# Residual stack of mixer, expert, feed-forward and attention blocks on 256 tokens

A Trainium2 kernel in Tile, and a series of changes to it. Each change is traced through the code, then its result is given.

One residual tile `x`, `[128, NC, T]` in F32, passes through a mixing front, a top-k expert block, feed-forward blocks, a recurrent block and a differential attention block. Most weights stream by DMA into `raw` slabs and are split into F32R high and low parts, so that several matmuls per product on TensorE keep nearly fp32 accuracy. Results land in PSUM banks that `bank()` hands out by kind, and VectorE and ScalarE read them back out. In `peer`, four `acc` banks accumulate over the whole `v_pair` loop, while `wh`, `wl` and `G` tiles rotate beside them. The framework orders the engines by the recorded accesses to each tile, and a tile waits for a free slot of its tag at its first write.

## The inputs

The reference program's inputs, by name, type and shape:

~~~text
x: float32 [1, 256, 1024]
c: float32 [1, 1024]
w_mod: float32 [1, 1024, 6144]
b_mod: float32 [1, 6144]
norm1_g: float32 [1, 1024]
w_in: float32 [1, 1024, 5648]
b_f: float32 [1, 16]
w_pool: float32 [1, 4, 128, 256]
pool_scale: float32 [1, 1024]
w_out: float32 [1, 1024, 1024]
norm2_g: float32 [1, 1024]
peer_w_query: float32 [1, 1024, 2048]
peer_sub_keys: float32 [1, 8, 2, 128, 128]
peer_u: float32 [1, 16384, 1024]
peer_v: float32 [1, 16384, 1024]
final_g: float32 [1024]
ffn_norm_2: float32 [2, 2, 1024]
ffn_w_in_2: float32 [2, 2, 1024, 5632]
ffn_w_out_2: float32 [2, 2, 2816, 1024]
mix_norm_2: float32 [2, 1024]
rwkv_mu_2: float32 [1, 6, 1024]
rwkv_w_rkv_2: float32 [1, 3, 1024, 1024]
rwkv_w0_2: float32 [1, 1024]
rwkv_w1_2: float32 [1, 1024, 64]
rwkv_w2_2: float32 [1, 64, 1024]
rwkv_a0_2: float32 [1, 1024]
rwkv_a1_2: float32 [1, 1024, 64]
rwkv_a2_2: float32 [1, 64, 1024]
rwkv_g1_2: float32 [1, 1024, 160]
rwkv_g2_2: float32 [1, 160, 1024]
rwkv_k_k_2: float32 [1, 1024]
rwkv_k_a_2: float32 [1, 1024]
rwkv_r_k_2: float32 [1, 16, 64]
rwkv_ln_g_2: float32 [1, 1024]
rwkv_ln_b_2: float32 [1, 1024]
rwkv_w_o_2: float32 [1, 1024, 1024]
kv_norm_2: float32 [1024]
w_kv_2: float32 [1024, 2048]
k_norm_2: float32 [64]
diff_w_q_2: float32 [1, 1024, 1024]
diff_q_norm_2: float32 [1, 64]
diff_lambda_2: float32 [1, 4, 64]
diff_subln_2: float32 [1, 128]
diff_w_o_2: float32 [1, 1024, 1024]
~~~

## The kernel

This version passes the check below. Parts that the changes do not touch are left out, as marked.

~~~python
from contextlib import ExitStack
import numpy as np
import concourse.bass as bass
import concourse.tile as tile
from concourse import mybir
F32 = mybir.dt.float32
F32R = mybir.dt.float32r
BF16 = mybir.dt.bfloat16
F16 = mybir.dt.float16
U32 = mybir.dt.uint32
AF = mybir.ActivationFunctionType
ALU = mybir.AluOpType
AX = mybir.AxisListType
PSUM = bass.MemoryType.PSUM
T = 256
RAW = 5
BANKS = {"g": (0, 1, 2), "s": (3, 4, 5), "n": (6, 7)}
PEER_BANKS = {"g": (0, 1), "t": (2, 7), "s": (3, 4, 5, 6)}
KKB = 1
D = 1024
NC = D // 128
NF = 2816
KF = NF // 128
def chained(*gens):
    for g in gens:
        yield from g
def weave(*gens):
    live = list(gens)
    while live:
        live = [g for g in live if next(g, live) is not live]
class Builder:
    def __init__(self, tc, ctx, a):
        self.tc, self.nc, self.ctx, self.a = tc, tc.nc, ctx, a
        self.uid = 0
        self.turn, self.banks = {}, BANKS
        self.const = ctx.enter_context(tc.tile_pool(name="const", bufs=1))
        self.slabs = ctx.enter_context(tc.tile_pool(name="slabs", bufs=1))
        self.ps = ctx.enter_context(tc.tile_pool(name="ps", bufs=1, space=PSUM))
        self.small = ctx.enter_context(tc.tile_pool(name="small", bufs=1))
        self.xpool = ctx.enter_context(tc.tile_pool(name="xres", bufs=1))
    def nm(self, s):
        self.uid += 1
        return f"{s}_{self.uid}"
    def bank(self, kind="g"):
        n = self.turn[kind] = self.turn.get(kind, -1) + 1
        i = self.banks[kind][n % len(self.banks[kind])]
        return self.ps.tile([128, 512], F32, tag=f"b{i}", name=self.nm(f"bk{i}"))
    def load_const(self, name, eng=None):
        src = self.a[name]
        t = self.const.tile(list(src.shape), F32, name="c_" + name)
        (eng or self.nc.scalar).dma_start(t, src)
        return t
    def setup(self):
        nc = self.nc
        self.vec = self.load_const("vecs")
        self.ones2 = self.const.tile([128, T], F32, name="ones")
        self.ones = self.ones2[:, :128]
        nc.vector.memset(self.ones2, 1.0)
        self.one_col = self.const.tile([128, 1], F32, name="one_col")
# ... lines 60 to 63 left out
        self.identb = self.const.tile([128, 128], BF16, name="identb")
        self.maskb = self.const.tile([128, 128], BF16, name="maskb")
        nc.vector.tensor_copy(self.identb, self.ident)
        nc.vector.tensor_copy(self.maskb, mask)
    def v(self, name, c):
        return self.vec[:, VEC[name], c:c + 1]
    def slab(self, src, n=1024, lo_eng=None):
        nc = self.nc
        raw = self.slabs.tile([128, 1024], F32, tag="raw", bufs=RAW, name=self.nm("raw"))
        hi = self.slabs.tile([128, 1024], F32R, tag="whi", bufs=2, name=self.nm("whi"))
        lo = self.slabs.tile([128, 1024], F32R, tag="wlo", bufs=2, name=self.nm("wlo"))
# ... lines 75 to 77 left out
        return hi, lo
    def mm3(self, out, slab, k0, kn, m, xh, xl, first, last):
        nc = self.nc
        hi, lo = slab
# ... lines 82 to 86 left out
        for i in range(kn):
            nc.tensor.matmul(out, l[:, i], xh[k0 + i], start=False, stop=last and i == kn - 1)
    def split(self, hi, lo, src):
        self.nc.scalar.activation(hi, src, AF.Copy)
        self.nc.vector.tensor_tensor(lo, src, hi, op=ALU.subtract)
    def lnexp(self, after):
        with self.tc.issue_after(after.ins):
            return self.nc.scalar.preload_act_table_set("natural_log_exp_and_others")
    def rstd_from(self, pool, ps, n, eps, tag="rs", bufs=2):
        v = pool.tile([128, T], F32, tag=tag + "v", bufs=bufs, name=self.nm("rv"))
        s = pool.tile([128, T], F32, tag=tag + "s", bufs=bufs, name=self.nm("rq"))
        self.nc.vector.tensor_scalar(v, ps, -0.5 / n, -0.5 * eps, op0=ALU.mult, op1=ALU.add)
        return self.rsqrt(v, s)
    def rsqrt(self, v, s):
        nc = self.nc
        nc.scalar.activation(s, v, AF.Ln, scale=-2.0)
        nc.scalar.activation(s, s, AF.Exp, scale=-0.5)
        nc.vector.tensor_tensor(v, v, s, op=ALU.mult)
        nc.vector.tensor_tensor(v, v, s, op=ALU.mult)
        nc.vector.scalar_tensor_tensor(s, v, 1.5, s, op0=ALU.add, op1=ALU.mult)
        return s
    def sumsq(self, pool, x, tag="sq", bufs=3):
        nc = self.nc
        ps = self.bank("s")
        for c in range(NC):
            sq = pool.tile([128, T], F32, tag=tag, bufs=bufs, name=self.nm("sq"))
            last = nc.scalar.activation(sq, x[:, c], AF.Square)
            nc.tensor.matmul(ps[:, :T], self.ones, sq, start=c == 0, stop=c == NC - 1)
        self.lnexp(last)
        return ps[:, :T]
    def xsplit(self, pool, x, gname):
        nc = self.nc
        hs, ls = [], []
        for c in range(NC):
            h = pool.tile([128, T], F32R, tag=f"xh{c}", name=self.nm("xh"))
            l = pool.tile([128, T], F32R, tag=f"xl{c}", name=self.nm("xl"))
            g = self.v(gname, c)
            nc.scalar.activation(h, x[:, c], AF.Copy, scale=g)
            nc.vector.scalar_tensor_tensor(l, x[:, c], g, h, op0=ALU.mult, op1=ALU.subtract)
            hs.append(h)
            ls.append(l)
        return hs, ls
    def ffn(self, x, i, rstd=None):
        nc, tc = self.nc, self.tc
        with tc.tile_pool(name=f"ffn{i}", bufs=1) as pool:
            xh, xl = self.xsplit(pool, x, f"ffn_norm{i}")
            if rstd is None:
                rstd = self.rstd_from(pool, self.sumsq(pool, x), D, 1e-6)
            rb = rstd[:, None, :].to_broadcast([128, 2, T])
            hh, hl = [], []
            w_in, w_out = self.a[f"ffn_in{i}"], self.a[f"ffn_out{i}"]
            for j in range(KF // 2):
                banks = []
                for gu in range(2):
                    bk = self.bank("g")
                    for e in range(2):
                        s = self.slab(w_in[gu * KF + 2 * j + e])
                        self.mm3(bk[:, e * T:(e + 1) * T], s, 0, NC, 128, xh, xl, True, True)
                    banks.append(bk[:, :].rearrange("p (e t) -> p e t", e=2))
                g = pool.tile([128, 2, T], F32, tag="g", bufs=3, name=self.nm("g"))
                u = pool.tile([128, 2, T], F32, tag="u", bufs=3, name=self.nm("u"))
                nc.vector.tensor_tensor(g, banks[0], rb, op=ALU.mult)
                nc.scalar.activation(g, g, AF.Silu)
                nc.vector.tensor_tensor(u, banks[1], rb, op=ALU.mult)
                nc.vector.tensor_tensor(u, u, g, op=ALU.mult)
                h = pool.tile([128, 2, T], F32R, tag=f"hh{j}", name=self.nm("hh"))
                l = pool.tile([128, 2, T], F32R, tag=f"hl{j}", name=self.nm("hl"))
                self.split(h, l, u)
                hh += [h[:, 0], h[:, 1]]
                hl += [l[:, 0], l[:, 1]]
            xn = x
            for mp in range(NC // 2):
                bk = self.bank("g")
                for e in range(2):
                    m = 2 * mp + e
                    o = bk[:, e * T:(e + 1) * T]
                    for k0 in range(0, KF, 8):
                        kn = min(8, KF - k0)
                        s = self.slab(w_out[m, :, k0:k0 + kn].rearrange("p k m -> p (k m)"), kn * 128)
                        self.mm3(o, s, k0, kn, 128, hh, hl, k0 == 0, k0 + kn == KF)
                b2 = bk[:, :].rearrange("p (e t) -> p e t", e=2)
                nc.vector.scalar_tensor_tensor(xn[:, 2 * mp:2 * mp + 2], b2, 0.5, x[:, 2 * mp:2 * mp + 2],
                                               op0=ALU.mult, op1=ALU.add)
        return xn
    def new_x(self):
        return self.xpool.tile([128, NC, T], F32, tag="x", bufs=1, name=self.nm("x"))
    def mod_block(self, e):
        nc = self.nc
        raw = self.slabs.tile([128, 1024], F32, tag="raw", bufs=RAW, name=self.nm("rawm"))
        nc.sync.dma_start(raw, self.a["w_mod"][e])
        nc.vector.tensor_tensor_reduce(out=raw, in0=raw, in1=self.cb, op0=ALU.mult, op1=ALU.add, scale=1.0,
                                       scalar=0.0, accum_out=self.mod[:, e:e + 1])
    def mod_bias(self, w, gname=None, c0=0, n=NC):
        nc = self.nc
        m = self.mod[:, w * NC + c0:w * NC + c0 + n]
        nc.vector.tensor_tensor(m, m, self.vec[:, VEC["b_mod0"] + w, c0:c0 + n], op=ALU.add)
        if gname:
            nc.vector.scalar_tensor_tensor(m, m, 1.0, self.vec[:, VEC[gname], c0:c0 + n], op0=ALU.add, op1=ALU.mult)
    def modulated(self, pool, x, rstd, wsc, wsh, keep=False):
        nc = self.nc
        hs, ls = [], []
        for c in range(NC):
            t = pool.tile([128, T], F32, tag="mt", bufs=4, name=self.nm("mt"))
            h = pool.tile([128, T], F32R, tag=f"xh{c}", name=self.nm("xh"))
            l = pool.tile([128, T], F32R, tag=f"xl{c}", name=self.nm("xl"))
            sc, sh = (self.mod[:, w * NC + c:w * NC + c + 1] for w in (wsc, wsh))
            nc.vector.tensor_tensor(t, x[:, c], rstd, op=ALU.mult)
            nc.scalar.activation(h, t, AF.Identity, scale=sc, bias=sh)
            nc.scalar.activation(t, t, AF.Identity, scale=sc, bias=sh)
            nc.gpsimd.tensor_tensor(l, t, h, op=ALU.subtract)
            hs.append(h)
            ls.append(l)
        return hs, ls
    def fm_pair(self, src, b, xh, xl, lo_eng=None):
        bk = self.bank("g")
        for e in range(2):
            self.mm3(bk[:, e * T:(e + 1) * T], self.slab(src[b + e], lo_eng=lo_eng), 0, NC, 128, xh, xl, True, True)
        return bk[:, :].rearrange("p (e t) -> p e t", e=2)
    def tm_block(self, src, b, xh, xl):
        nc = self.nc
        bk = self.bank("g")
        for half in range(2):
# ... lines 209 to 211 left out
            for tt in range(2):
                o = bk[:, tt * 256:(tt + 1) * 256]
                for i in range(4):
                    k = half * 4 + i
                    xht, xlt = xh[k][:, tt * 128:(tt + 1) * 128], xl[k][:, tt * 128:(tt + 1) * 128]
                    nc.tensor.matmul(o, xht, h[:, i], start=k == 0 and tt == 0, stop=False)
                    nc.tensor.matmul(o, xlt, h[:, i], start=False, stop=False)
                    nc.tensor.matmul(o, xht, l[:, i], start=False, stop=k == 7 and tt == 1)
        return bk[:, :].rearrange("p (e t) -> p e t", e=2)
    def softmax_rows(self, pool, bk, n, w, rec_tag):
        nc = self.nc
        mx = pool.tile([128, 4], F32, tag="mx", bufs=4, name=self.nm("mx"))
        sm = pool.tile([128, 4], F32, tag="sm", bufs=4, name=self.nm("sm"))
        P = pool.tile([128, 2 * w], F32, tag="P" + rec_tag, bufs=2, name=self.nm("P"))
# ... lines 226 to 232 left out
    def front(self, x):
        nc, tc, a = self.nc, self.tc, self.a
        self.mod = self.small.tile([128, 6 * NC], F32, name="mod")
        with tc.tile_pool(name="front", bufs=1) as pool:
            self.cb = pool.tile([128, D], F32, name="cb")
            nc.scalar.dma_start(self.cb, a["c"].to_broadcast([128, D]))
            wpool = pool.tile([128, 4, 256], F32, name="wpool")
            icnt = pool.tile([128, 4, T], F32, name="icnt")
            fcon = pool.tile([128, 7 + 16], F32, name="fcon")
# ... lines 242 to 261 left out
            def mod(n):
                for _ in range(n):
                    next(mods, None)
            def pair(b0, j):
                mod(b0 < 28)
                bk = self.fm_pair(w_in, b0 + 2 * j, xh, xl)
                return bk
            sga = pool.tile([128, NC, T], F32, name="sga")
            sgb = pool.tile([128, NC, T], F32, name="sgb")
# ... lines 271 to 273 left out
            fz = pool.tile([128, T], F32, tag="fz", name="fz")
            fa = pool.tile([128, T], F32, tag="fa", name="fa")
            F = pool.tile([128, T], F32, tag="F", name="F")
# ... lines 277 to 282 left out
            Fh = pool.tile([128, T], F32R, name="Fh")
            Fl = pool.tile([128, T], F32R, name="Fl")
            self.split(Fh, Fl, F)
            FA = pool.tile([128, T], F32R, name="FA")
            FB0 = pool.tile([128, T], F32, name="FB0")
# ... lines 288 to 300 left out
            def project(m):
                kk = pool.tile([128, 2, T], F32, tag="k", bufs=2, name=self.nm("k"))
                q = pool.tile([128, 2, T], F32, tag="q", bufs=2, name=self.nm("q"))
                v = pool.tile([128, 2, 256], F32, tag="v", bufs=2, name=self.nm("v"))
# ... lines 305 to 311 left out
            def attend(m, kk, q, v):
                FB = pool.tile([128, 4, T], F32R, tag="FB", bufs=2, name=self.nm("FB"))
# ... lines 314 to 333 left out
                for j in range(4):
# ... lines 335 to 343 left out
                    pt = pool.tile([128, 384], F32, tag="pt", bufs=3, name=self.nm("pt"))
# ... lines 345 to 352 left out
                t = pool.tile([128, 2, T], F32, tag=f"yb{m}", name=self.nm("yb"))
# ... lines 354 to 361 left out
            u = pool.tile([128, 4, T + 16], F32, name="u")
            u2 = pool.tile([128, 4, T + 16], F32, name="u2")
            pooled = pool.tile([128, 4, T], F32, name="pooled")
            nc.gpsimd.memset(u[:, :, :16], 0.0)
            nc.gpsimd.memset(u2[:, :, :16], 0.0)
            for j in range(2):
                bk = pair(0, j)
                nc.scalar.activation(u[:, 2 * j:2 * j + 2, 16:], bk, AF.Copy)
                nc.scalar.activation(pooled[:, 2 * j:2 * j + 2], bk, AF.Copy)
            src, dst = u, u2
            for s in range(4):
                d = 1 << s
                nc.vector.tensor_tensor(dst[:, s:, 16:], src[:, s:, 16:], src[:, s:, 16 - d:16 - d + T], op=ALU.add)
                t = pool.tile([128, T], F32, tag="pw", bufs=2, name=self.nm("pw"))
                nc.gpsimd.tensor_tensor(t, dst[:, s, 16:], icnt[:, s], op=ALU.mult)
                nc.gpsimd.tensor_tensor(pooled[:, s], t, pooled[:, s], op=ALU.subtract)
                src, dst = dst, src
            yh, yl = [], []
            for g in range(4):
                nc.scalar.activation(sga[:, 2 * g:2 * g + 2], pair(20, g), AF.Sigmoid)
                bk = self.bank("s")
                for e in range(2):
                    c = 2 * g + e
                    nc.tensor.matmul(bk[:, e * T:(e + 1) * T], wpool[:, g, e * 128:(e + 1) * 128], pooled[:, g],
                                     start=True, stop=True)
                    t = pool.tile([128, T], F32, tag="yt", bufs=3, name=self.nm("yt"))
                    nc.vector.scalar_tensor_tensor(t, bk[:, e * T:(e + 1) * T], self.v("pool_scale", c), sga[:, c],
                                                   op0=ALU.mult, op1=ALU.mult)
                    nc.vector.tensor_tensor(t, t, y[c], op=ALU.add)
                    h = pool.tile([128, T], F32R, tag=f"yh{c}", name=self.nm("yh"))
                    l = pool.tile([128, T], F32R, tag=f"yl{c}", name=self.nm("yl"))
                    self.split(h, l, t)
                    yh.append(h)
                    yl.append(l)
            mod(6 * NC)
            for j in range(4):
                bk = self.fm_pair(a["w_out"], 2 * j, yh, yl)
                for e in range(2):
                    c = 2 * j + e
# ... lines 401 to 403 left out
    def peer(self, x, tap=lambda n, t: None):
        nc, tc, a = self.nc, self.tc, self.a
        NI = 128
        HALF = 64
        RUN, E2B = 36, 2
        AHEAD, GAP = 24, 8
        TB = 16
        self.banks, self.turn = PEER_BANKS, {}
        with tc.tile_pool(name="peer", bufs=1) as pool:
            rstd = self.rstd_from(pool, self.sumsq(pool, x), D, 1e-6)
            hh, hl = self.modulated(pool, x, rstd, 4, 3)
            i1T = pool.tile([128, T], F16, name="i1T")
            i2T = pool.tile([128, T], F16, name="i2T")
            gp = pool.tile([128, 2, T], F16, name="gp")
            iota = pool.tile([128, NI, 8], F16, name="iotaT")
            A = {}
            def u_pair(n, lo_eng=None):
# ... lines 421 to 424 left out
                t = pool.tile([128, 2, T], F32, tag="A", bufs=RUN // 2, name=self.nm("A"))
                nc.scalar.activation(t, bk[:, :].rearrange("p (e t) -> p e t", e=2), AF.Gelu)
                A[n] = t
            with tc.tile_pool(name="topk", bufs=1) as tp:
                it = tp.tile([128, NI, 8], F32, name="it")
                nc.scalar.dma_start(it, a["iota"])
                nc.vector.tensor_copy(iota, it)
                i16 = tp.tile([128, 16], F32, name="i16")
                nc.vector.tensor_copy(i16, it[:, :16, 0])
                keys = tp.tile([128, 16, 128], F32, name="keys")
                nc.scalar.dma_start(keys, a["sub_keys"])
                sc = tp.tile([128, 2, 16, 128], F32, name="sc")
                V = tp.tile([128, 2, 16, 16], F32, name="V")
                IX = tp.tile([128, 2, 16, 16], U32, name="IX")
                for j in range(8):
                    q = tp.tile([128, 2, T], F32, tag="q", bufs=2, name=self.nm("q"))
# ... lines 441 to 454 left out
                IF = tp.tile([128, 16, 2, 16], F32, name="IF")
                nc.vector.tensor_copy(IF, IX[:, :, :, :].rearrange("p t (h r) k -> p (t h) r k", r=2))
                Vv = V[:, :, :, :].rearrange("p t (h r) k -> p (t h) r k", r=2)
                cand = tp.tile([128, 16, 136], F32, name="cand")
# ... lines 459 to 465 left out
                TS = tp.tile([128, 16, 16], F32, name="TS")
                PX = tp.tile([128, 16, 16], U32, name="PX")
                for th in range(16):
                    self.top16(cand[:, th], TS[:, th], PX[:, th])
                ai = tp.tile([128, 16, 16], U32, name="ai")
                bi = tp.tile([128, 16, 16], U32, name="bi")
                af = tp.tile([128, 16, 16], F32, name="af")
                bf = tp.tile([128, 16, 16], F32, name="bf")
                pf = tp.tile([128, 16, 16], F32, name="pf")
                mf = tp.tile([128, 16, 16], F32, name="mf")
# ... lines 476 to 484 left out
                ge = tp.tile([128, 16, 16], F32, name="ge")
                gs = tp.tile([128, 16], F32, name="gs")
# ... lines 487 to 492 left out
                for r, p in ((0, af), (1, bf)):
                    o = tp.tile([128, 16, 16], F32, name=f"sel{r}")
                    for tt in range(2):
                        th = slice(8 * tt, 8 * tt + 8)
                        eq = tp.tile([128, 8, 16, 16], F32, tag="eq", bufs=1, name=self.nm("eq"))
# ... lines 498 to 506 left out
                gT = tp.tile([128, T], F32, name="gT")
# ... lines 508 to 515 left out
            with tc.tile_pool(name="gate", bufs=1) as gpool:
                G = {}
                def gate_half(r):
                    g = gpool.tile([128, HALF, T], F32, tag="G", bufs=1, name=self.nm("G"))
                    for tb in range(T // TB):
                        ts = slice(tb * TB, (tb + 1) * TB)
                        e1 = gpool.tile([128, NI, TB], F16, tag="e1", bufs=2, name=self.nm("e1"))
                        e2 = gpool.tile([128, HALF, TB], F16, tag="e2", bufs=E2B, name=self.nm("e2"))
# ... lines 524 to 529 left out
                        ep = gpool.tile([128, 2, HALF, TB], F16, tag="ep", bufs=2, name=self.nm("ep"))
# ... lines 531 to 542 left out
                def v_pair(n):
# ... lines 544 to 547 left out
                    wh = gpool.tile([128, 2, T], F32R, tag="wh", bufs=2, name=self.nm("wh"))
                    wl = gpool.tile([128, 2, T], F32R, tag="wl", bufs=2, name=self.nm("wl"))
# ... lines 550 to 560 left out
                for n in range(RUN // 2):
                    u_pair(n, nc.gpsimd)
                acc = [self.bank("s") for _ in range(4)]
                nu = RUN // 2
                for n in range(NI // 4):
# ... lines 566 to 570 left out
                for n in range(NI // 4, NI // 2):
                    for i in range(GAP if n == NI // 4 else 1):
                        if nu < NI // 2:
                            u_pair(nu, nc.gpsimd if n == NI // 4 else None)
                            nu += 1
                    v_pair(n)
                x2 = x
                for c in range(NC):
                    nc.vector.scalar_tensor_tensor(x2[:, c], acc[c // 2][:, (c % 2) * T:(c % 2 + 1) * T],
                                                   self.mod[:, 5 * NC + c:5 * NC + c + 1], x[:, c],
                                                   op0=ALU.mult, op1=ALU.add)
        self.banks, self.turn = BANKS, {}
        return x2
    def top16(self, s, v, ix):
        nc = self.nc
        nc.vector.max(out=v[:, 0:8], in_=s)
        nc.vector.max_index(out=ix[:, 0:8], in_max=v[:, 0:8], in_values=s)
        nc.vector.match_replace(out=s, in_to_replace=v[:, 0:8], in_values=s, imm_value=-3.0e38)
        nc.vector.max(out=v[:, 8:16], in_=s)
        nc.vector.max_index(out=ix[:, 8:16], in_max=v[:, 8:16], in_values=s)
    def final_norm(self, x, gname):
        nc = self.nc
        y = x
        with self.tc.tile_pool(name="fnorm", bufs=1) as pool:
            rstd = self.rstd_from(pool, self.sumsq(pool, x), D, 1e-6)
            for c in range(NC):
                nc.vector.scalar_tensor_tensor(y[:, c], x[:, c], self.v(gname, c), rstd, op0=ALU.mult, op1=ALU.mult)
        return y
    def rsq_block(self, src, eps, n, sq, v, s, mx=None, kind="n"):
        nc = self.nc
        e = src.shape[1]
        nc.scalar.activation(sq, src, AF.Square)
        bk = self.bank(kind)[:, :e * T].rearrange("p (e t) -> p e t", e=e)
        for i in range(e):
            nc.tensor.matmul(bk[:, i], self.blk, sq[:, i], start=True, stop=True)
        if mx is not None:
            nc.vector.tensor_scalar(v, bk, mx, -0.5, op0=ALU.max, op1=ALU.mult)
        else:
            nc.vector.tensor_scalar(v, bk, -0.5 / n, -0.5 * eps, op0=ALU.mult, op1=ALU.add)
        return self.rsqrt(v, s)
    def rwkv(self, x, tap=lambda n, t: None):
        nc, tc, a = self.nc, self.tc, self.a
        LC = float(np.exp(-0.5))
        with tc.tile_pool(name="rwkv", bufs=1) as pool:
            rmask = pool.tile([128, T], F32, name="rmask")
            pmask = pool.tile([128, 2, 64], F32, name="pmask")
            lmask = pool.tile([128, 6, 32], F32, name="lmask")
            cen = pool.tile([128, 128], F32, name="cen")
            for t, n in ((rmask, "rmask"), (pmask, "pmask"), (lmask, "lmask"), (cen, "cen")):
                nc.scalar.dma_start(t, a[n])
            PC = pool.tile([128, NC, 4], F32, name="PC")
            def b8(slot, dt=F32):
                return pool.tile([128, 2048], dt, tag=f"b{slot}", name=self.nm(f"b{slot}"))
            def fmv(t):
                return t[:, :].rearrange("p (c t) -> p c t", c=NC)
            def tl(n, bufs=2):
                return pool.tile([128, T], F32, tag=n, bufs=bufs, name=self.nm(n))
            def t2(slot, shape=(2, T)):
                t = pool.tile([128, 512], F32, tag=f"t2{slot}", name=self.nm(f"t2{slot}"))
                return t[:, :].rearrange("p (a b) -> p a b", a=shape[0])
            def chunks(ap):
                return ap.rearrange("p (c t) -> p c t", c=4)
# ... lines 633 to 650 left out
            def wide(src, m):
                t = self.slabs.tile([128, 1024], F32, tag="raw", bufs=RAW, name=self.nm("raww"))
                nc.sync.dma_start(t[:m], src)
                return t
            def lora1(src, m, xs, func, name):
                bk = self.bank("g")
                self.mm3(bk[:m, :T], self.slab(src, NC * m), 0, NC, m, xs[0], xs[1], True, True)
                t = tl(name, 1)[:m]
                nc.scalar.activation(t, bk[:m, :T], func)
                return t
# ... lines 661 to 667 left out
            def kpair(j):
                bk = self.fm_pair(a["rk_k"], 2 * j, *xk)
                nc.scalar.activation(k[:, 2 * j:2 * j + 2], bk, AF.Copy)
# ... lines 671 to 684 left out
            BK = [five(BKb[c // 4])[:, c % 4] for c in range(NC)]
            AR = [five(ARb[c // 4])[:, c % 4] for c in range(NC)]
# ... lines 687 to 719 left out
            def products(c):
                for e in range(2):
# ... lines 722 to 728 left out
                    for w in range(2):
                        nc.vector.tensor_tensor(PM[c // 4][w][:, :, 2 * (c % 4) + e], b5[:, :, w],
                                                pmask[:, w:w + 1, :].to_broadcast([128, 4, 64]), op=ALU.mult)
            def inverse(n):
                h0, kind = 8 * n, "sn"[n]
                lm = lambda l: lmask[:, l, None, :].to_broadcast([128, 16, 32])
                t32 = lambda i: t2("abcdefghij"[5 * n + i], (16, 32))
                def blkmm(lhsT, rhs):
                    bk = self.bank(kind)[:, :].rearrange("p (h t) -> p h t", h=16)
                    for h in range(16):
                        for b in range(4):
                            nc.tensor.matmul(bk[brow[b], h], lhsT[brow[b], h], rhs[brow[b], h], start=True,
                                             stop=True, tile_position=(32 * b, 32 * b))
                    return bk
                N, Xc, XT = t32(0), t32(1), t32(2)
                pm = PM[n][0][:, :, :, :].rearrange("p (k a) h t -> p k a h t", k=2)
                for b in range(4):
                    c0 = 32 * (b % 2)
                    nc.vector.tensor_copy(N[brow[b]].rearrange("p (k h) t -> p k h t", k=2),
                                          pm[brow[b], :, 0 if b >= 2 else 1, :, c0:c0 + 32])
                nc.vector.tensor_tensor(Xc, N, lm(0), op=ALU.mult)
                nc.vector.tensor_tensor(Xc, Xc, lm(5), op=ALU.add)
                nc.vector.transpose(flat(XT), flat(Xc))
                yield
                for l in range(1, 5):
                    Nm, T1 = t32(3), t32(4)
                    nc.gpsimd.tensor_tensor(Nm, N, lm(l), op=ALU.mult)
                    b1 = blkmm(Nm, XT)
                    nc.scalar.activation(T1, b1, AF.Copy)
                    yield
                    b2 = blkmm(T1, Xc)
                    nc.vector.tensor_tensor(Xc, b2, Xc, op=ALU.add)
                    nc.vector.transpose(flat(XT), flat(Xc))
                    yield
                T2 = t32(4)
                for b in (0, 2):
                    par = 1 if b == 0 else 0
                    b1 = self.bank(kind)[:, :].rearrange("p (h t) -> p h t", h=16)
                    for i in range(16):
                        nc.tensor.matmul(b1[brow[b + 1], i], pm[brow[b], i // 8, par, i % 8, 32:64], XT[brow[b], i],
                                         start=True, stop=True, tile_position=(32 * b, 32 * b + 32))
                    nc.scalar.activation(T2[brow[b + 1]], b1[brow[b + 1]], AF.Copy)
                yield
                for b in (0, 2):
                    b2 = self.bank(kind)[:, :].rearrange("p (h t) -> p h t", h=16)
                    for i in range(16):
                        nc.tensor.matmul(b2[brow[b], i], T2[brow[b + 1], i], Xc[brow[b + 1], i],
                                         start=True, stop=True, tile_position=(32 * b + 32, 32 * b))
                    v4 = lambda t: t.rearrange("p (k h) t -> p k h t", k=2)
                    hs = slice(h0, h0 + 8)
                    nc.scalar.activation(X[brow[b], :, hs, 32:64], v4(b2[brow[b]]), AF.Copy)
                    nc.vector.tensor_copy(X[brow[b], :, hs, 0:32], v4(Xc[brow[b]]))
                    nc.vector.tensor_copy(X[brow[b + 1], :, hs, 32:64], v4(Xc[brow[b + 1]]))
                yield
# ... lines 783 to 795 left out
            UVp, UV = [], []
            def values(j, xs):
                bk = self.tm_block(a["rk_v"], j, *xs)
                for par in range(2):
                    pr = slice(64 * par, 64 * par + 64)
                    nc.scalar.activation(UVp[par][pr, :, 4 * j:4 * j + 4],
                                         bk[pr].rearrange("p e (h i) -> p e h i", h=4), AF.Copy)
                yield
            PM = [None, None]
            def pm_tiles(A):
                PM[A] = [b8(s)[:, :].rearrange("p (k h t) -> p k h t", k=4, h=8) for s in ((13, 14), (5, 6))[A]]
# ... lines 807 to 836 left out
            X = b8(15)[:, :].rearrange("p (k h t) -> p k h t", k=2, h=16)
# ... lines 838 to 841 left out
            weave(inverse(0), second_half())
            def lookups(A):
                for cp in range(2):
                    bk = self.bank("sn"[A])[:, :].rearrange("p (i q t) -> p i q t", q=2, i=4)
                    for par in range(2):
                        ch = 2 * cp + par
                        kr, br = slice(64 * par, 64 * par + 64), slice(64 * (1 - par), 128 - 64 * par)
                        for i in range(4):
                            for q in range(2):
                                h = 8 * A + 2 * i + q
                                nc.tensor.matmul(bk[br, i, q], PM[A][0][kr, ch, 2 * i + q], UV[ch][kr, h], start=True,
                                                 stop=True, tile_position=(64 * par, 64 * (1 - par)))
                        nc.scalar.activation(UV[ch][br, 8 * A:8 * A + 8], bk[br].rearrange("p i q t -> p (i q) t"),
                                             AF.Copy)
                    yield
            BT = [None, None]
            def transposed(A):
                BT[A] = b8(11 + A)[:, :].rearrange("p (k c n) -> p k c n", k=4, c=4)
                for c in range(4 * A, 4 * A + 4):
                    t = t2(("ab", "hi")[A][c % 2], (4, 128))
                    nc.gpsimd.tensor_tensor(t, BK[c].rearrange("p k a t -> p k (a t)"),
                                            PC[:, c, :, None].to_broadcast([128, 4, 128]), op=ALU.mult)
                    bk = self.bank("g")
                    for ch in range(4):
                        nc.tensor.transpose(bk[:, ch * 128:(ch + 1) * 128], t[:, ch], self.ident)
                    nc.scalar.activation(BT[A][:, :, c % 4], bk[:, :].rearrange("p (k n) -> p k n", k=4), AF.Copy)
                    yield
            states = [[], []]
            def chain(A):
                S, kind = None, "sn"[A]
                hp0 = 4 * A
                hold = [t[:, 4 * i:4 * i + 4] for t in (t2(n, (8, 64)) for n in ("cd", "fg")[A]) for i in range(2)]
                for ch in range(4):
                    par, cp = ch % 2, ch // 2
                    br = slice(64 * (1 - par), 128 - 64 * par)
                    u = UV[ch][br, 8 * A:8 * A + 8].rearrange("p (i q) t -> p i q t", q=2)
                    states[A].append(S)
                    if S is not None:
                        for q in range(2):
                            er = slice(64 * q, 64 * q + 64)
                            bk = self.bank(kind)[:, :T].rearrange("p (i t) -> p i t", i=4)
                            for i in range(4):
                                nc.tensor.matmul(bk[br, i], AR[hp0 + i][er, ch, 0], S[er, i], start=True, stop=True,
                                                 tile_position=(64 * q, 64 * (1 - par)))
                            nc.vector.tensor_tensor(u[:, :, q], bk[br], u[:, :, q], op=ALU.add)
                        yield
                    bk = self.bank(kind)[:, :].rearrange("p (i q t) -> p i q t", q=2, i=4)
                    for i in range(4):
                        for q in range(2):
                            nc.tensor.matmul(bk[br, i, q], X[br, cp, 2 * (hp0 + i) + q], u[:, i, q],
                                             start=True, stop=True, tile_position=(64 * (1 - par), 64 * (1 - par)))
                    nc.scalar.activation(u, bk[br], AF.Copy)
                    yield
                    if ch < 3:
                        bs = self.bank(kind)[:, :T].rearrange("p (i t) -> p i t", i=4)
                        for i in range(4):
                            for e in range(2):
                                nc.tensor.matmul(bs[64 * e:64 * e + 64, i], BT[A][:, ch, i, 64 * e:64 * e + 64],
                                                 UV[ch][:, 2 * (hp0 + i) + e], start=True, stop=True)
                        Sn, Sd = hold[ch], hold[3]
                        if S is None:
                            nc.vector.tensor_copy(Sn, bs)
                        else:
                            nc.gpsimd.tensor_tensor(Sd, S, PC[:, hp0:hp0 + 4, ch:ch + 1].to_broadcast([128, 4, 64]),
                                                    op=ALU.mult)
                            nc.vector.tensor_tensor(Sn, bs, Sd, op=ALU.add)
                        S = Sn
                        yield
            def outputs(A):
                hp0 = 4 * A
                for ch in range(4):
                    par, cp, S = ch % 2, ch // 2, states[A][ch]
                    by = self.bank("g")[:, :T].rearrange("p (i t) -> p i t", i=4)
                    for i in range(4):
                        for e in range(2):
                            er, h = slice(64 * e, 64 * e + 64), 2 * (hp0 + i) + e
                            nc.tensor.matmul(by[er, i], UV[ch][:, h], PM[A][1][:, ch, 2 * i + e], start=True, stop=S is None)
                            if S is not None:
                                nc.tensor.matmul(by[er, i], S[er, i], AR[hp0 + i][er, ch, 1], start=False, stop=True)
                    nc.scalar.activation(Y[:, hp0:hp0 + 4, 64 * ch:64 * ch + 64], by, AF.Copy)
                    yield
            Y = fmv(b8(4))
            weave(inverse(1), chained(*[values(j, late["xv"]) for j in range(4)], lookups(0), transposed(0), chain(0)))
            for _ in chained(lookups(1), transposed(1)):
                pass
            tap("X", X)
            yh, yl, tails = [], [], []
            yhh, yll = fmv(b8(7, F32R)), fmv(b8(8, F32R))
            def finish(j):
                A = j // 2
                if j % 2 == 0:
                    tails[:] = [t[:, 1024 * k:1024 * k + 1024].rearrange("p (c t) -> p c t", c=4)
                                for t in [b8(i) for i in ((2, 13, 11), (5, 12, 14))[A]] for k in range(2)]
                    if A == 0:
                        late["g2"] = tails[5][:, :, :].rearrange("p c t -> p (c t)")
                        nc.sync.dma_start(late["g2"], a["rk_g2"][:128])
                        late["g2b"] = [t2(n, (1, 512))[:32, 0] for n in "ab"]
                        for i, t in enumerate(late["g2b"]):
                            nc.sync.dma_start(t, a["rk_g2"][128:, 512 * i:512 * i + 512])
                g2, g2b, tg, tgb = late["g2"], late["g2b"][A], late["tg"], late["tgb"]
                vb, yc, sq, v, s = (t[:, 2 * (j % 2):2 * (j % 2) + 2] for t in tails[:5])
                for par in range(2):
                    pr = slice(64 * par, 64 * par + 64)
# ... lines 945 to 951 left out
                cs = slice(2 * j, 2 * j + 2)
                nc.gpsimd.tensor_tensor(vb, vb, bon[:, cs], op=ALU.mult)
                for e in range(2):
                    nc.gpsimd.tensor_scalar(vb[:, e], vb[:, e], self.v("rk_lnb", 2 * j + e), None, op0=ALU.add)
# ... lines 956 to 993 left out
    def norm_heads(self, pool, out, bk, rstd, g):
        nc = self.nc
        t, sq, v, rs = (pool.tile([128, 2, T], F32, tag="nh" + n, bufs=2, name=self.nm("nh")) for n in "tqvs")
        nc.vector.tensor_tensor(t, bk, rstd[:, None, :].to_broadcast([128, 2, T]), op=ALU.mult)
        self.rsq_block(t, 1e-6, 64.0, sq, v, rs)
        nc.vector.scalar_tensor_tensor(out, t, g, rs, op0=ALU.mult, op1=ALU.mult)
    def diff(self, x, kvh, kvl, kvr):
        nc, tc, a = self.nc, self.tc, self.a
        lam_init = 0.8 - 0.6 * float(np.exp(-0.3))
        with tc.tile_pool(name="diff", bufs=1) as pool:
            qn, kn = (pool.tile([128, NC, T], F32, name=n) for n in ("qn", "kn"))
            v = pool.tile([128, 2, D], F32, name="vsh")
            lam = pool.tile([128, 4, 64], F32, name="lam")
            ab = pool.tile([128, 384], F32, name="ab")
            nc.scalar.dma_start(ab, a["alibi"])
            nc.scalar.dma_start(lam, a["diff_lambda"].to_broadcast([128, 256]))
            rcol = pool.tile([128, 2], F32, name="rcol")
# ... lines 1011 to 1014 left out
            def keys(m):
                self.norm_heads(pool, kn[:, 2 * m:2 * m + 2], self.fm_pair(a["w_k"], 2 * m, kvh, kvl), kvr,
                                self.v("heads_g", 0))
            def values(m):
                bk = self.tm_block(a["w_vs"], m, kvh, kvl)
                for tt in range(2):
                    nc.scalar.activation(v[:, tt, 256 * m:256 * m + 256], bk[:, tt], AF.Copy, scale=rcol[:, tt:tt + 1])
            def queries(m):
                self.norm_heads(pool, qn[:, 2 * m:2 * m + 2], self.fm_pair(a["w_q"], 2 * m, xh, xl), rstd, cols[:, 0:1])
# ... lines 1024 to 1027 left out
            cols = pool.tile([128, 2], F32, name="cols")
            nc.vector.tensor_scalar(cols[:, 0:1], self.v("heads_g", 1), 0.125, None, op0=ALU.mult)
            nc.vector.tensor_scalar(cols[:, 1:2], self.v("heads_g", 2), 1.0 - lam_init, None, op0=ALU.mult)
            ls = pool.tile([128, 2], F32, name="ls")
            nl = pool.tile([128, 1], F32, name="nl")
# ... lines 1033 to 1037 left out
            abb = pool.tile([128, 384], BF16, name="abb")
            nc.vector.tensor_copy(abb, ab)
            ids = pool.tile([128, 8, 128], BF16, name="ids")
# ... lines 1041 to 1043 left out
            def attend(m):
# ... lines 1045 to 1060 left out
                for c in range(2):
# ... lines 1062 to 1070 left out
                    pt = pool.tile([128, 384], F32, tag="pt", bufs=3, name=self.nm("pt"))
# ... lines 1072 to 1080 left out
                sq, w, rs = (pool.tile([128, 2, T], F32, tag="nh" + n, bufs=2, name=self.nm("on")) for n in "qvs")
# ... lines 1082 to 1088 left out
                h = pool.tile([128, 2, T], F32R, tag=f"yh{m}", name=self.nm("yh"))
                l = pool.tile([128, 2, T], F32R, tag=f"yl{m}", name=self.nm("yl"))
# ... lines 1091 to 1094 left out
            keys(1)
            values(1)
            queries(0)
            attend(0)
            queries(1)
            keys(2)
            values(2)
            attend(1)
            queries(2)
            keys(3)
            values(3)
            attend(2)
            queries(3)
            attend(3)
            for half in range(2):
                for _ in self.out_half(x, a["w_do"], half, yh, yl):
                    pass
        return x
def trainium_blocks(tc, a, out):
    with ExitStack() as ctx:
        b = Builder(tc, ctx, a)
        b.setup()
        x = b.new_x()
        for c in range(NC):
            tc.nc.scalar.dma_start(x[:, c], a["xT"][:, c])
        x = b.front(x)
        x = b.peer(x)
        x = b.final_norm(x, "final_g")
        x = b.ffn(x, 0)
        x = b.rwkv(x)
        x = b.ffn(x, 1)
        shared = ctx.enter_context(tc.tile_pool(name="shared", bufs=1))
        kvh, kvl = b.xsplit(shared, x, "kv_norm")
        rstd = b.rstd_from(shared, b.sumsq(shared, x), D, 1e-6)
        x = b.ffn(x, 2, rstd)
        x = b.diff(x, kvh, kvl, rstd)
        x = b.ffn(x, 3)
        for c in range(NC):
            tc.nc.sync.dma_start(out[:, c], x[:, c])
VECN = (["norm1_g", "norm2_g", "final_g", "pool_scale", "mix_norm0", "mix_norm1", "kv_norm"]
        + [f"mu{i}" for i in range(6)] + ["rk_w0", "rk_a0", "rk_kk", "rk_ka", "rk_rk", "rk_lng", "rk_lnb"]
        + ["heads_g"] + [f"ffn_norm{i}" for i in range(4)] + [f"b_mod{i}" for i in range(6)])
VEC = {n: i for i, n in enumerate(VECN)}
def fm(w):
    k, m = w.shape
    return w.reshape(k // 128, 128, m // 128, 128).transpose(2, 1, 0, 3)
def fm1(w):
    r = fm(w)
    return r.reshape(r.shape[0], 128, -1)
def halves(w):
    return fm(w).reshape(4, 2, 128, 2, 4, 128).transpose(3, 0, 2, 1, 4, 5).reshape(2, 4, 128, 1024)
def tm(w):
    k, m = w.shape
    return w.reshape(2, 4, 128, m // 256, 256).transpose(3, 0, 2, 1, 4).reshape(m // 256, 2, 128, 1024)
def constants():
# ... lines 1150 to 1164 left out
    g["lmask"] = np.tile(np.stack(lm, axis=1).astype(np.float32), (4, 1, 1))
# ... lines 1166 to 1179 left out
def layout(inp):
# ... lines 1181 to 1223 left out
    hg[0], hg[1], hg[2] = np.tile(f("k_norm_2"), 2), np.tile(f("diff_q_norm_2")[0], 2), f("diff_subln_2")[0]
# ... lines 1225 to 1231 left out
def kernel(**inputs):
# ... lines 1233 to 1236 left out
    aps = {n: nc.dram_tensor(f"in_{n}_dram", v.shape, mybir.dt.from_np(v.dtype), kind="ExternalInput").ap()
           for n, v in arrays.items()}
    out = nc.dram_tensor("out_0_dram", (128, NC, T), F32, kind="ExternalOutput").ap()
# ... lines 1240 to 1245 left out
~~~

## The check

Each version is built for the chip and then run in the instruction-level simulator with its race detector on. The run must end, and the outputs must be finite and agree with the reference within bounds. A version can fail by a data race (a PSUM bank conflict among them), a semaphore race, a deadlock, NaN or inf, wrong values, a read of memory that it has not written, or a refusal by the build. The simulator fills memory that was never written with NaN and refuses most reads of bytes that still belong to an earlier tile. Tile gives a tile its slot at its first write; tiles of one tag take their slots in the order in which the code first writes them, while other ready work may be reordered; a deadlock over slots is found when the kernel is built.

## Change 1, to the kernel above

~~~diff
--- before.py
+++ after.py
@@ -192,8 +192,8 @@
             sc, sh = (self.mod[:, w * NC + c:w * NC + c + 1] for w in (wsc, wsh))
             nc.vector.tensor_tensor(t, x[:, c], rstd, op=ALU.mult)
             nc.scalar.activation(h, t, AF.Identity, scale=sc, bias=sh)
-            nc.scalar.activation(t, t, AF.Identity, scale=sc, bias=sh)
-            nc.gpsimd.tensor_tensor(l, t, h, op=ALU.subtract)
+            nc.vector.tensor_scalar(t, t, sc, sh, op0=ALU.mult, op1=ALU.add)
+            (nc.vector if c % 3 == 2 else nc.gpsimd).tensor_tensor(l, t, h, op=ALU.subtract)
             hs.append(h)
             ls.append(l)
         return hs, ls
@@ -378,7 +378,7 @@
                 src, dst = dst, src
             yh, yl = [], []
             for g in range(4):
-                nc.scalar.activation(sga[:, 2 * g:2 * g + 2], pair(20, g), AF.Sigmoid)
+                last = nc.scalar.activation(sga[:, 2 * g:2 * g + 2], pair(20, g), AF.Sigmoid)
                 bk = self.bank("s")
                 for e in range(2):
                     c = 2 * g + e
~~~

The change moves the second affine of `modulated` from `nc.scalar.activation` to `nc.vector.tensor_scalar`, sends every third subtraction to `nc.vector`, and binds each Sigmoid of the `g` loop in `front` to the name `last`. Two things are to be checked: whether the in-place write of `t` comes after the activation that makes `h` has read `t`, and whether `h` plus `l` still gives the modulated value within bounds.

For each chunk, `nc.vector.tensor_tensor` writes `t`, `nc.scalar.activation(h, t, ...)` reads it, and `nc.vector.tensor_scalar(t, t, sc, sh, ...)` then overwrites it. The last two stand on different engines, and both name the tile `t`. The framework records the write after the read and makes VectorE wait for the activation. The subtraction reads `t` and `h` behind both writers, on `nc.vector` for c = 2 and 5 and on `nc.gpsimd` for the other six. The same recorded accesses order it on either engine. `mt` has four slots, and each is freed by its own chunk's subtraction, which needs no later chunk.

`sc` and `sh` are `[128, 1]` columns of the F32 tile `self.mod`, so the two pointer scalars share a dtype as VectorE requires. The Trainium skill's ScalarE page gives the activation's affine one fp32 rounding; the vector form multiplies and then adds in fp32. The low part is `t` minus `h`, taken from the new `t`, so `h` plus `l` reproduces that fp32 value but for the F32R rounding of `l`. The name `last` issues no instruction.

Verdict: it passes the check.

Result: the version passed the check.

## Change 2, to the kernel above

This one passes the check and is taken as given; a later change starts from it.

~~~diff
--- before.py
+++ after.py
@@ -114,6 +114,21 @@
             nc.tensor.matmul(ps[:, :T], self.ones, sq, start=c == 0, stop=c == NC - 1)
         self.lnexp(last)
         return ps[:, :T]
+    def sumsq_acc(self, pool, x, gname=None):
+        nc, n = self.nc, 2 if gname else 1
+        for c in range(NC):
+            t = pool.tile([128, n, T], F32, tag="sqa" if c else "sqs", bufs=2 if c else 1, name=self.nm("sq"))
+            last = nc.scalar.activation(t[:, 0], x[:, c], AF.Square)
+            if gname:
+                last = nc.scalar.activation(t[:, 1], x[:, c], AF.Square, scale=self.v(gname, c))
+            if c:
+                nc.gpsimd.tensor_tensor(acc, acc, t, op=ALU.add)
+            else:
+                acc = t
+        self.lnexp(last)
+        ps = self.bank("s")[:, :n * T]
+        nc.tensor.matmul(ps, self.ones, acc[:, :, :].rearrange("p n t -> p (n t)"), start=True, stop=True)
+        return ps.rearrange("p (n t) -> p n t", n=n)
     def xsplit(self, pool, x, gname):
         nc = self.nc
         hs, ls = [], []
~~~

## Change 3, on top of change 2

~~~diff
--- before.py
+++ after.py
@@ -14,9 +14,9 @@
 PSUM = bass.MemoryType.PSUM
 T = 256
 RAW = 5
-BANKS = {"g": (0, 1, 2), "s": (3, 4, 5), "n": (6, 7)}
-PEER_BANKS = {"g": (0, 1), "t": (2, 7), "s": (3, 4, 5, 6)}
-KKB = 1
+BANK_BUFS = {"A": 2, "B": 1, "C": 3, "D": 1, "E": 1}
+BANKS = {"g": "AAB", "s": "C", "n": "DE"}
+PEER_BANKS = {"g": "A", "t": "BE", "s": "CCCD"}
 D = 1024
 NC = D // 128
 NF = 2816
@@ -135,18 +135,33 @@
         for c in range(NC):
             h = pool.tile([128, T], F32R, tag=f"xh{c}", name=self.nm("xh"))
             l = pool.tile([128, T], F32R, tag=f"xl{c}", name=self.nm("xl"))
-            g = self.v(gname, c)
+            g = self.v(gname, c) if isinstance(gname, str) else gname[:, c:c + 1]
             nc.scalar.activation(h, x[:, c], AF.Copy, scale=g)
             nc.vector.scalar_tensor_tensor(l, x[:, c], g, h, op0=ALU.mult, op1=ALU.subtract)
             hs.append(h)
             ls.append(l)
         return hs, ls
-    def ffn(self, x, i, rstd=None):
+    def ffn(self, x, i, final=None, shared=None):
         nc, tc = self.nc, self.tc
         with tc.tile_pool(name=f"ffn{i}", bufs=1) as pool:
-            xh, xl = self.xsplit(pool, x, f"ffn_norm{i}")
-            if rstd is None:
-                rstd = self.rstd_from(pool, self.sumsq(pool, x), D, 1e-6)
+            gain = f"ffn_norm{i}"
+            if final:
+                gain = pool.tile([128, NC], F32, name="gain")
+                nc.vector.tensor_tensor(gain, self.vec[:, VEC[final]], self.vec[:, VEC[f"ffn_norm{i}"]], op=ALU.mult)
+            xh, xl = self.xsplit(pool, x, gain)
+            ss = self.sumsq_acc(pool, x, final)
+            rstd = self.rstd_from(shared or pool, ss[:, 0], D, 1e-6)
+            if final:
+                v, s = (pool.tile([128, T], F32, name=n) for n in ("v3", "s3"))
+                nc.vector.tensor_tensor(v, rstd, rstd, op=ALU.mult)
+                nc.vector.tensor_tensor(v, ss[:, 1], v, op=ALU.mult)
+                nc.vector.tensor_scalar(v, v, -0.5 / D, -0.5e-6, op0=ALU.mult, op1=ALU.add)
+                self.rsqrt(v, s)
+                for c in range(NC):
+                    nc.vector.scalar_tensor_tensor(x[:, c], x[:, c], self.v(final, c), rstd, op0=ALU.mult, op1=ALU.mult)
+                nc.vector.tensor_tensor(s, s, rstd, op=ALU.mult)
+                rstd = s
+            kv = None
             rb = rstd[:, None, :].to_broadcast([128, 2, T])
             hh, hl = [], []
             w_in, w_out = self.a[f"ffn_in{i}"], self.a[f"ffn_out{i}"]
@@ -169,6 +184,8 @@
                 self.split(h, l, u)
                 hh += [h[:, 0], h[:, 1]]
                 hl += [l[:, 0], l[:, 1]]
+                if shared and j == 1:
+                    kv = self.xsplit(shared, x, "kv_norm") + (rstd,)
             xn = x
             for mp in range(NC // 2):
                 bk = self.bank("g")
@@ -182,7 +199,7 @@
                 b2 = bk[:, :].rearrange("p (e t) -> p e t", e=2)
                 nc.vector.scalar_tensor_tensor(xn[:, 2 * mp:2 * mp + 2], b2, 0.5, x[:, 2 * mp:2 * mp + 2],
                                                op0=ALU.mult, op1=ALU.add)
-        return xn
+        return kv
     def new_x(self):
         return self.xpool.tile([128, NC, T], F32, tag="x", bufs=1, name=self.nm("x"))
     def mod_block(self, e):
@@ -603,14 +620,6 @@
         nc.vector.match_replace(out=s, in_to_replace=v[:, 0:8], in_values=s, imm_value=-3.0e38)
         nc.vector.max(out=v[:, 8:16], in_=s)
         nc.vector.max_index(out=ix[:, 8:16], in_max=v[:, 8:16], in_values=s)
-    def final_norm(self, x, gname):
-        nc = self.nc
-        y = x
-        with self.tc.tile_pool(name="fnorm", bufs=1) as pool:
-            rstd = self.rstd_from(pool, self.sumsq(pool, x), D, 1e-6)
-            for c in range(NC):
-                nc.vector.scalar_tensor_tensor(y[:, c], x[:, c], self.v(gname, c), rstd, op0=ALU.mult, op1=ALU.mult)
-        return y
     def rsq_block(self, src, eps, n, sq, v, s, mx=None, kind="n"):
         nc = self.nc
         e = src.shape[1]
@@ -1132,18 +1141,15 @@
         x = b.new_x()
         for c in range(NC):
             tc.nc.scalar.dma_start(x[:, c], a["xT"][:, c])
-        x = b.front(x)
-        x = b.peer(x)
-        x = b.final_norm(x, "final_g")
-        x = b.ffn(x, 0)
-        x = b.rwkv(x)
-        x = b.ffn(x, 1)
-        shared = ctx.enter_context(tc.tile_pool(name="shared", bufs=1))
-        kvh, kvl = b.xsplit(shared, x, "kv_norm")
-        rstd = b.rstd_from(shared, b.sumsq(shared, x), D, 1e-6)
-        x = b.ffn(x, 2, rstd)
-        x = b.diff(x, kvh, kvl, rstd)
-        x = b.ffn(x, 3)
+        b.front(x)
+        b.peer(x)
+        b.ffn(x, 0, final="final_g")
+        b.rwkv(x)
+        b.ffn(x, 1)
+        with tc.tile_pool(name="shared", bufs=1) as shared:
+            kv = b.ffn(x, 2, shared=shared)
+            b.diff(x, *kv)
+        b.ffn(x, 3)
         for c in range(NC):
             tc.nc.sync.dma_start(out[:, c], x[:, c])
 VECN = (["norm1_g", "norm2_g", "final_g", "pool_scale", "mix_norm0", "mix_norm1", "kv_norm"]
~~~

The change rewrites the bank tables as letters with `BANK_BUFS`, folds the final norm into `ffn`, and has `ffn` also produce `kv` for `diff`. Two things are to be checked: whether `bank()` gives each letter's tag enough slots for the four `acc` tiles of `peer` to be live together, and whether `xsplit` and `sumsq_acc` read `x` before the `final` loop overwrites it.

`bank()` keeps its line `return self.ps.tile([128, 512], F32, tag=f"b{i}", ...)`, and pool `ps` is opened with `bufs=1`. The letters of "CCCD" therefore become the tags `bC` and `bD`, with one slot each; the call passes no `bufs`, so the 3 in `BANK_BUFS` never reaches it. `acc = [self.bank("s") for _ in range(4)]` takes four consecutive turns, which are `bC` three times and `bD` once.

All four tiles must live together, because the loop that reads `acc[c // 2]` follows the last `v_pair(n)`. The first `bC` tile keeps the slot until that loop. The second `bC` tile's first matmul, in the first `v_pair`, waits for it, so that call's `wh` operand stays held, and the next call's likewise. With `bufs=2` the third `wh` has no slot, later `v_pair` calls stop, the closing loop never becomes ready, and `bC` is never freed.

In `ffn`, `xsplit` and `sumsq_acc` precede the `final` loop in code, and the recorded reads of `x` hold its overwrite back. That place is in order, but `peer` already cannot be scheduled.

Verdict: it deadlocks.

Result: the version deadlocked.

~~~text
DeadlockException: Deadlock detected!
Tile wh_790_5544 (needed by I-5546, InstActivation from kernel.py::90) is waiting for a slot of tag 'wh' of pool 'gate' (bufs=2); all of that tag's slots are held by wh_766_5351, wh_774_5416.
Tile G_1214_8942 (needed by I-8966, InstActivation from kernel.py::571) is waiting for a slot of tag 'G' of pool 'gate' (bufs=1); all of that tag's slots are held by G_537_3539.
Tile e1_1230_9069 (needed by I-9071, InstTensorTensor from kernel.py::559) is waiting for a slot of tag 'e1' of pool 'gate' (bufs=2); all of that tag's slots are held by e1_1220_8985, e1_1225_9027.
Tile bkB_1223_8991 (needed by I-8992, InstMatmult from kernel.py::570) is waiting for a slot of tag 'bB' of pool 'ps' (bufs=1); all of that tag's slots are held by bkB_1218_8949.
[cut]
~~~

## Change 4, to the kernel above

~~~diff
--- before.py
+++ after.py
@@ -14,9 +14,9 @@
 PSUM = bass.MemoryType.PSUM
 T = 256
 RAW = 5
-BANKS = {"g": (0, 1, 2), "s": (3, 4, 5), "n": (6, 7)}
-PEER_BANKS = {"g": (0, 1), "t": (2, 7), "s": (3, 4, 5, 6)}
-KKB = 1
+BANK_BUFS = {"A": 2, "B": 1, "C": 3, "D": 1, "E": 1}
+BANKS = {"g": "AAB", "s": "C", "n": "DE"}
+PEER_BANKS = {"g": "A", "t": "BE", "s": "CCCD"}
 D = 1024
 NC = D // 128
 NF = 2816
~~~

The change replaces the bank numbers in `BANKS` and `PEER_BANKS` by strings of letters, adds the table `BANK_BUFS`, and removes `KKB`. Two things are to be checked: whether the tags that `bank()` forms from these letters have enough slots for the four `acc` tiles of `peer` to be live at once, and whether no remaining line of the kernel needs `KKB`.

The tag in `bank()` is `f"b{i}"`, where `i` is now one letter of a string, and the tile call gives no `bufs`. Pool `ps` was opened with `bufs=1`, so each of the five tags `bA` to `bE` owns a single slot and `BANK_BUFS` has no effect on the pool. In `peer` the kind "s" walks "CCCD"; the four calls that build `acc` ask for `bC` three times and `bD` once. Four tiles thus share two slots.

They cannot take turns. `acc` accumulates over `v_pair(0)` to `v_pair(63)` and is read by the `scalar_tensor_tensor` loop after them. The first `bC` tile is held for that read. The next `bC` tile's first matmul waits for the slot, which keeps the `wh` tile of `v_pair(0)` and then that of `v_pair(1)` unreleased. `wh` has `bufs=2`, so `v_pair(2)` cannot write its own. The loop never finishes, the closing read never becomes ready, and the first `bC` tile stays: the circle is closed.

`KKB` was a plain Python constant, printed only at its definition; deleting it moves no slot.

Verdict: it deadlocks.

Result: the version deadlocked.

~~~text
DeadlockException: Deadlock detected!
Tile wh_790_5544 (needed by I-5546, InstActivation from kernel.py::90) is waiting for a slot of tag 'wh' of pool 'gate' (bufs=2); all of that tag's slots are held by wh_766_5351, wh_774_5416.
Tile G_1214_8942 (needed by I-8966, InstActivation from kernel.py::539) is waiting for a slot of tag 'G' of pool 'gate' (bufs=1); all of that tag's slots are held by G_537_3539.
Tile e1_1230_9069 (needed by I-9071, InstTensorTensor from kernel.py::527) is waiting for a slot of tag 'e1' of pool 'gate' (bufs=2); all of that tag's slots are held by e1_1220_8985, e1_1225_9027.
Tile bkB_1223_8991 (needed by I-8992, InstMatmult from kernel.py::538) is waiting for a slot of tag 'bB' of pool 'ps' (bufs=1); all of that tag's slots are held by bkB_1218_8949.
[cut]
~~~
